# A change to a kernel

A Trainium2 kernel in raw Bass. Each change is traced through the code before it is run; then its result is given, and at the end why.

## The inputs

From the reference program:

~~~python
D_MODEL = 1024
BATCH = 1
SEQ = 512
DEPTH = 4
DEC_BATCH = 8
DEC_SEQ = 8
PAST_LEN = 1024
PAGE_SIZE = 128
N_MIXERS = 3
N_A_LAYERS = (DEPTH + 2) // 3
N_B_LAYERS = (DEPTH + 1) // 3
N_C_LAYERS = DEPTH // 3
A_HEAD = 64
A_HEADS = D_MODEL // A_HEAD
A_DECAY_LORA = 64
A_ICLR_LORA = 64
A_GATE_LORA = 128
A_GN_EPS = 64e-5
A_N_MIX = 6
B_HEAD = 64
B_HEADS = D_MODEL // B_HEAD
Q_BLOCK = 128
C_WIDTH = 3
D_FF = 2816
FFN_WIDTH = 3
RMS_EPS = 1e-6
POOL_NUM = 5
POOL_DEN = 4
kernel_name = "hybrid_rwkv7_fox_shortconv_convffn_step"
~~~

The reference program's inputs, by name, type and shape:

~~~text
x_prompt: float32 [1, 512, 1024]
x_sample: float32 [8, 8, 1024]
state_wkv: float32 [2, 8, 16, 64, 64]
state_shift: float32 [2, 8, 1024]
cache_k: float32 [1, 80, 128, 16, 64]
cache_v: float32 [1, 80, 128, 16, 64]
cache_logf: float32 [1, 80, 128, 16]
state_conv_mix: float32 [1, 8, 2, 1024]
state_conv_ffn: float32 [4, 8, 2, 2816]
page_table: int32 [8, 8]
norm_mix_g: float32 [4, 1024]
norm_ffn_g: float32 [4, 1024]
a_mu: float32 [2, 6, 1024]
a_w_rkv: float32 [2, 3, 1024, 1024]
a_w0: float32 [2, 1024]
a_w1: float32 [2, 1024, 64]
a_w2: float32 [2, 64, 1024]
a_a0: float32 [2, 1024]
a_a1: float32 [2, 1024, 64]
a_a2: float32 [2, 64, 1024]
a_g1: float32 [2, 1024, 128]
a_g2: float32 [2, 128, 1024]
a_k_k: float32 [2, 1024]
a_k_a: float32 [2, 1024]
a_r_k: float32 [2, 16, 64]
a_lnx_g: float32 [2, 1024]
a_lnx_b: float32 [2, 1024]
a_w_out: float32 [2, 1024, 1024]
b_w_in: float32 [1, 1024, 4112]
b_f_bias: float32 [1, 16]
b_q_norm_g: float32 [1, 64]
b_k_norm_g: float32 [1, 64]
b_w_out: float32 [1, 1024, 1024]
c_w_in: float32 [1, 1024, 3072]
c_conv_w: float32 [1, 3, 1024]
c_w_out: float32 [1, 1024, 1024]
f_w_up: float32 [4, 1024, 5632]
f_conv_w: float32 [4, 3, 2816]
f_conv_b: float32 [4, 2816]
f_w_down: float32 [4, 2816, 1024]
~~~

## The kernel

This version passes the check below. Parts that the changes do not touch are left out, as marked.

~~~python
from contextlib import ExitStack
import numpy as np
import concourse.bass as bass
from concourse import mybir
F32 = mybir.dt.float32
F32R = mybir.dt.float32r
I32 = mybir.dt.int32
ALU = mybir.AluOpType
ACT = mybir.ActivationFunctionType
AX = mybir.AxisListType
P = 128
D = 1024
KD = D // P
TP = 512
NS, TS = 8, 8
TSN = NS * TS
T = TP + TSN
# ... lines 18 to 23 left out
RAWS, SPL = 4, 2
# ... lines 25 to 31 left out
class Map:
    def __init__(self, at):
        self.at = at
    def take(self, n):
        at = self.at
        self.at += (n + 31) // 32 * 32
        return at
def params(depth=DEPTH):
    cols, at = {}, 0
# ... lines 41 to 53 left out
def const_columns():
    where, at = {}, 0
    for name, w in (("ones", P), ("ident", P), ("heads", P), ("neg", P), ("identr", P), ("negr", P), ("m8", TSN),
                    ("seq", NS), ("negn", NS * TS), ("qm", TS), ("hs", 30), ("h16", 16), ("s64", TSN), ("hq4", 4),
                    ("qa", 4 * TS)):
        where[name] = (at, w)
        at += w
# ... lines 61 to 67 stand in the diff
NCK = TP // CT
DECAY = float(np.exp(-0.5))
GN_EPS = 64e-5
def mask_columns():
    where, at = {}, 0
    for name, w in (("d0", CT), ("dt0", CT), ("et0", CT), ("ak0", CT), ("r0", CT), ("d1", CT), ("dt1", CT),
                    ("ak1", CT), ("r1", CT), ("ist", CT), ("seqm", NS), ("scan1", TP), ("scan0", TP)):
        where[name] = (at, w)
        at += w
    return where, at
MASKS, NMASK = mask_columns()
def build_program(nc, I, O, mixers=MIXERS):
    depth = len(mixers)
    PC, NPAR = params()
    ctx = ExitStack()
    with ctx:
        m = Map((nc.sbuf_base + 31) // 32 * 32)
# ... lines 85 to 91 left out
        xh_at = m.at
# ... lines 93 to 102 left out
        f = Map(big)
# ... lines 104 to 115 left out
        assert f.at <= nc.sbuf_usable_end, (f.at, nc.sbuf_usable_end)
        xt = at("xt", [2, T], F32, misc)
        b = Map(big)
# ... lines 119 to 141 left out
        assert b.at <= nc.sbuf_usable_end, (b.at, nc.sbuf_usable_end)
        kv_ = Map(xh_at)
# ... lines 144 to 147 left out
        assert kv_.at <= xh_at + 8 * KD * T
        def flat3(t):
            return t[:].rearrange("p a b -> p (a b)")
        a = Map(big)
        rkv = at("rkv", [3 * KD, T], F32, a.take(12 * KD * T))
        at_xn, at_dx = a.take(4 * KD * T), a.take(4 * KD * T)
        xn, dx = at("xn", [KD, T], F32, at_xn), at("dx", [KD, T], F32, at_dx)
# ... lines 155 to 164 left out
        assert a.at <= misc
        a1 = Map(misc)
        zz, csum, pprev, pinv, kraw, kn = (
            at("a_" + k, [n, NCK, CT], F32, a1.take(4 * n * TP)) for k, n in
            (("zz", 2), ("csum", 1), ("pprev", 1), ("pinv", 1), ("kraw", 1), ("kn", 1)))
        sst = at("a_sst", [2, 64], F32, a1.take(512))
        xb, ust = at("a_xb", [64], F32, a1.take(256)), at("a_ust", [64], F32, a1.take(256))
        assert a1.at <= at_rstd, a1.at - misc
        a2 = Map(at_rstd + 4 * T)
        lora2 = at("lora2", [2 * D], F32, a2.take(8 * D))
# ... lines 175 to 181 stand in the diff
                "vst")}
            sl["ar"] = at(f"ar{s_}", [NCK, 2, CT], F32, w.take(8 * TP))
            if s_:
                plus = sl["m4"]
                ar3 = at("ar3", [NCK, 2, CT], F32, where + 4 * 4 * TP)
                for k in ("m2", "m3", "m4"):
                    sl[k] = slots[0][k]
# ... lines 189 to 198 stand in the diff
        def pst(b, lo=0, hi=T):
            return ps[:, tile_cols(b) + lo:tile_cols(b) + hi]
        STAT = 2
        s_const, s_r2 = sem("s_const"), sem("s_r2")
        s_raw = [sem(f"s_raw{i}") for i in range(RAWS)]
        s_hi, s_lo = sem("s_hi"), sem("s_lo")
        s_mm = sem("s_mm")
        s_ev = [sem("s_ev0"), sem("s_ev1")]
# ... lines 207 to 221 left out
        (a_ld, a_xn, a_dx, a_sh, a_w2, a_z, a_k1, a_k2, a_zz, a_kn, a_sg, a_cs, a_cm, a_kr, a_kv, a_kk, a_ex,
# ... lines 223 to 231 left out
        plan, c, n = {}, 0, 0
        conv0, hist_of, rows, loads = {}, {}, 0, 0
        NRES = 0
        NCONST = 3
# ... lines 236 to 242 stand in the diff
                names += [("in", 24, 24)]
            if kind != "n":
                names += [("out", 8, 8)]
            names += [("up", 44, 44), ("down", 24, 8)]
            for name, nch, ntile in names:
                ph = Ph()
                ph.c0, ph.nch, ph.n0, ph.ntile = c, nch, n, ntile
# ... lines 250 to 252 left out
                if name == "up" or (kind, name) == ("c", "in"):
                    conv0[layer, name], hist_of[layer, name] = rows, loads
                    rows, loads = rows + (KF if name == "up" else KD), loads + 1
                plan[layer, name] = ph
# ... lines 257 to 260 left out
        for layer, (kind, _) in enumerate(mixers):
            if kind != "n":
                n_norm[layer, "mix"] = q
                q += 1
                if kind == "a":
                    row0[layer, "mix"] = r0
                    r0 += len(MIX) * KD
# ... lines 268 to 272 left out
            if kind == "b":
# ... lines 274 to 278 left out
        def norm_behind(layer, name):
            nxt = (layer, "ffn") if name == "out" else (layer + 1, "mix")
            if nxt not in raw_norm:
                return None
# ... lines 283 to 288 stand in the diff
                if not isinstance(i, int) or c >= RAWS:
                    sp.wait_ge(s_lo, i * RAWS + c - RAWS + 1)
                src = I["w"][c] if isinstance(i, int) else I["w"][bass.ds(i * RAWS + c, 1)].rearrange("o p c -> p (o c)")
                sp.dma_start(raw[:, c % RAWS], src.rearrange("p (k c) -> p k c", c=P)).then_inc(s_raw[c % RAWS], 16)
            c = first
            while c < min(RAWS, last):
                load(c)
                c += 1
            n = (last - c) // RAWS
# ... lines 298 to 302 left out
            while c < last:
                load(c)
                c += 1
        def split_hi(act, c, i=0, step=0):
# ... lines 307 to 309 left out
            if c >= SPL:
                act.wait_ge(s_mm, i * step + c - SPL + 1)
            act.activation(wh[:, c % SPL], raw[:, c % RAWS], ACT.Copy).then_inc(s_hi, 1)
# ... lines 313 to 318 left out
        def chunk_mm(pe, c, n, rh, rl, k0=0, nk=CH, first=True, last=True, i=0, cstep=0, nstep=0, row_ready=None,
# ... lines 320 to 323 left out
            for k in range(nk):
# ... lines 325 to 328 left out
                for a in range(2):
                    out = pst(n % 2, a * HT, (a + 1) * HT)
# ... lines 331 to 334 left out
                    mm = pe.matmul(out, w_l, rhs_h, start=False, stop=(last and k == nk - 1))
                if row_used is not None and k < nk - 1:
                    mm.then_inc(row_used, 1)
            mm.then_inc(s_mm, 1)
# ... lines 339 to 342 left out
        def norm_act(act, q, to):
            act.activation(warm[:], eps[:], ACT.Sqrt)
            act.wait_ge(s_squ, KD + q * (2 + KD))
            act.activation(to[:], pst(STAT), ACT.Sqrt, bias=eps[:], scale=1.0 / D).then_inc(s_rs, 1)
        def raw_hi(act, g, k, i=0):
# ... lines 348 to 350 left out
            act.activation(xh[:, bass.ds(i * 4 + k, 1)], x[:, bass.ds(i * 4 + k, 1)], ACT.Copy,
# ... lines 352 to 369 left out
        def add_squares(pe, b, ready, start=False, stop=False):
            pe.wait_ge(s_sq, ready)
            for a in range(2):
                mm = pe.matmul(pst(STAT, a * HT, (a + 1) * HT), ones, sq[:, b, a * HT:(a + 1) * HT],
                               start=start, stop=stop)
            mm.then_inc(s_squ, 1)
        def rounds(eng, n, ph, flat_=False):
            if flat_ or ph.c0 + ph.nch == NCHUNK:
                yield from range(n)
            else:
                with eng.Fori(0, n) as i:
                    yield i
        def res_act(act, ph, per, g=None, place=None, lead=None):
            r = ph.res
            act.wait_ge(s_squ, squ0(r))
            act.activation(sq[:, 1], con[:, 0:T], ACT.Copy, scale=0.0).then_inc(s_sq, 1)
            for i in rounds(act, 2, ph, place is not None or lead is not None):
                for j in range(4):
                    if lead is not None and i * 4 + j == 0:
                        lead()
                    for e in range(per - 1):
                        split_hi(act, ph.c0 + per * j + e + 2, i, 4 * per)
# ... lines 392 to 395 left out
                    n = ph.n0 + j
# ... lines 397 to 402 left out
                    split_hi(act, ph.c0 + per * j + per + 1, i, 4 * per)
        def res_dve(dve, ph, per, g=None, place=None, flat_=False):
            for i in rounds(dve, 2, ph, place is not None or flat_):
                for j in range(4):
                    for e in range(per - 1):
                        split_lo(dve, ph.c0 + per * j + e + 2, i, 4 * per)
# ... lines 409 to 412 left out
                    dve.wait_ge(s_mm, i * 4 * per + ph.c0 + per * (j + 1))
# ... lines 414 to 458 left out
        def up_act(act, layer):
            ph = plan[layer, "up"]
            fb, fw, up = PC["fb", layer], PC["fw", layer], conv0[layer, "up"]
            with act.Fori(0, KF // 2) as i:
                for u in range(2):
# ... lines 464 to 473 left out
                    act.activation(hh[:, bass.ds(i * 2 + u, 1)], one(hf[:]), ACT.Copy).then_inc(s_hh, 1)
        def up_dve(dve, layer):
            ph = plan[layer, "up"]
            fw, up = PC["fw", layer], conv0[layer, "up"]
            with dve.Fori(0, KF // 2) as i:
                for u in range(2):
                    c, n, p = ph.c0 + 2 * u, ph.n0 + 2 * u, up + u
                    dve.wait_ge(s_mm, i * 4 + c + 1)
# ... lines 482 to 496 left out
                    dve.wait_ge(s_mm, i * 4 + c + 2)
# ... lines 498 to 527 left out
        def convmix_act(act, layer):
            ph, fw, r0 = plan[layer, "in"], PC["cw", 0], conv0[layer, "in"]
            with act.Fori(0, 2) as i:
                for j in range(4):
                    c, n, r, u = ph.c0 + 3 * j, ph.n0 + 3 * j, r0 + j, j % 2
# ... lines 533 to 535 left out
                    act.activation(conv[:, u, 2:GW], gate[:, u, 0:GW - 2], ACT.Copy,
# ... lines 537 to 539 left out
                    act.activation(hh[:, bass.ds(i * 4 + j, 1)], one(hf[:]), ACT.Copy).then_inc(s_hh, 1)
        def convmix_dve(dve, layer):
            ph, fw, r0 = plan[layer, "in"], PC["cw", 0], conv0[layer, "in"]
            with dve.Fori(0, 2) as i:
                for j in range(4):
                    c, n, r, u = ph.c0 + 3 * j, ph.n0 + 3 * j, r0 + j, j % 2
                    dve.wait_ge(s_mm, i * 12 + c + 1)
                    dve.tensor_tensor(sq[:, u], pst(n % 2), rs2[:], ALU.mult).then_inc(s_ev[n % 2], 1)
                    split_lo(dve, c + 2, i, 12)
                    dve.wait_ge(s_mm, i * 12 + c + 2)
                    dve.wait_ge(s_pad, i * 4 + r + 1)
                    dve.wait_ge(s_ev[n % 2], i * 6 + turns(n) + 1)
                    for part in range(2):
                        mul = dve.tensor_tensor(hist(gate[:, u], part), tok(sq[:, u], part),
                                                tok(pst((n + 1) % 2), part), ALU.mult)
# ... lines 555 to 567 left out
                    dve.wait_ge(s_mm, i * 12 + c + 3)
                    dve.wait_ge(s_sr, i * 4 + r + 1)
                    for part in range(2):
                        mul = dve.tensor_tensor(tok(hf[:], part), hist(conv[:, u], part),
                                                tok(pst((n + 2) % 2), part), ALU.mult)
# ... lines 573 to 577 left out
        def rows_pe(pe, ph, q, e, per):
            for c in range(per):
                if c == 0:
                    first_chunk(pe, ph.c0, ph.n0, q, e)
                else:
                    chunk_mm(pe, ph.c0 + c, ph.n0 + c, xh, xl)
            with pe.Fori(0, ph.nch // per - 1) as i:
                for c in range(per, 2 * per):
                    chunk_mm(pe, ph.c0 + c, ph.n0 + c, xh, xl, i=i, cstep=per, nstep=per)
        def bank(n, w=512):
# ... lines 588 to 591 left out
        def a_norm_act(act, layer, j):
# ... lines 593 to 595 left out
            act.activation(rstd[:], pst(STAT), ACT.Sqrt, bias=eps[:], scale=1.0 / D).then_inc(s_rs, 1)
# ... lines 597 to 626 left out
        def mix_rows_dve(dve, layer, j, n):
# ... lines 628 to 631 left out
            for k in range(KD):
                if k >= 2 or n:
                    dve.wait_ge(s_xl, r0 + k - 1)
                mu = PC["mu", j] + MIX[n][1] * KD + k
# ... lines 636 to 640 left out
        def mix_rows_act(act, layer, j, n):
            r0 = row0[layer, "mix"] + n * KD
            for k in range(KD):
                act.wait_ge(s_xt, r0 + k + 1)
                if n and k < KD - 1:
                    act.wait_ge(a_row, ((len(MIX) - 1) * j + n - 1) * (KD - 1) + k + 1)
                elif n:
# ... lines 648 to 654 stand in the diff
                for k in range(ph.nch):
# ... lines 656 to 661 stand in the diff
        def mix_chunk_dve(dve, j, ph, n, name, k):
            split_lo(dve, ph.c0 + k + 2)
            if name == "v" and k == 2:
                parts = (knt[:, 0:64], knt[0:64, 64:80])
                dve.wait_ge(a_kr, 5 * j + 2)
# ... lines 667 to 671 left out
        def mix_chunk_act(act, j, ph, n, name, k):
            m_ = ph.n0 + k
            split_hi(act, ph.c0 + k + 2)
            act.wait_ge(s_mm, ph.c0 + k + 1)
            if name == "g1":
                op = act.activation(sg[:], pst(m_ % 2), ACT.Sigmoid)
            elif name == "w1":
                op = act.activation(la[0:64], pst(m_ % 2)[0:64], ACT.Tanh)
            elif name == "a1":
                op = act.activation(la[64:P], pst(m_ % 2)[64:P], ACT.Copy)
            else:
                if name == "k":
                    kk = PC["kk", j] + k
# ... lines 685 to 691 stand in the diff
                act.activation(knt[:, 0:64], bank(7, 64), ACT.Sqrt).then_inc(a_kr, 1)
                act.activation(knt[0:64, 64:80], bank(7)[0:64, 64:80], ACT.Sqrt).then_inc(a_kr, 1)
        def key_squares(pe, j, k):
            pe.wait_ge(a_k2, KD * j + k + 1)
# ... lines 696 to 701 left out
        def mix_pe(pe, layer, j, n):
            name = MIX[n][0]
            ph = plan[layer, name]
            r0 = row0[layer, "mix"] + n * KD
            for k in range(ph.nch):
                chunk_mm(pe, ph.c0 + k, ph.n0 + k, xh, xl, row_ready=(s_xl, r0 + 1) if k == 0 else None,
                         row_used=a_row if k == ph.nch - 1 and n + 1 < len(MIX) else None)
                if name == "k" and k:
# ... lines 710 to 715 stand in the diff
                self.gb = gb
                self.ar = ars[c % 3]
            def cnt(self, n, k):
                return n * (NBAT * self.j + self.c) + k
            def own(self, which, k):
                n, ns = COUNTS[which]
                return AHEAD[which] * (self.j + 1) + (KD * n + ns) * self.j + n * self.c + k
            def tile(self, n, k):
                return n * (KD * self.j + self.c) + k
            def at(self, first):
                return slice(first + self.c, first + self.c + 1)
            def row(self, t, first):
                if self.prompt:
                    return t[:, self.at(first), 0:TP].rearrange("p o (c t) -> p (o c) t", t=CT)
                return t[:, first:first + KD, TP:T]
            def per(self, c0):
                if self.prompt:
                    return par[:, self.at(c0)].to_broadcast([P, TP]).rearrange("p (c t) -> p c t", t=CT)
                return par[:, c0:c0 + KD].unsqueeze(2).to_broadcast([P, KD, CT])
        def flat(t):
            return t.rearrange("p a b -> p (a b)")
        def after(eng, s, v):
            if v > 0:
                eng.wait_ge(s, v)
# ... lines 740 to 756 left out
        def gn_mean(pe, G):
            pe.wait_ge(a_oe, G.cnt(1, 1) + 1)
            pe.matmul(bank(G.gb), heads, G.row(rkv, 0), start=True, stop=True).then_inc(a_g, 1)
# ... lines 760 to 783 left out
        def root(act, part, w):
            act.activation(part, part, ACT.Sqrt, bias=gneps[0:w], scale=1.0 / 64).then_inc(a_kr, 1)
# ... lines 786 to 794 left out
        def finish_row(dve, j, n, b):
            finish(dve, j, n, rkv[:, n, 0:TP], rkv[:, KD + n, 0:TP], bank(b))
        def row_hi(act, j, n):
            act.wait_ge(a_ga, NF * j + n + 1)
            act.activation(ohi[:, n, 0:TP], rkv[:, n, 0:TP], ACT.Copy).then_inc(a_gh, 1)
        def row_lo(dve, j, n):
            dve.wait_ge(a_gh, NF * j + n + 1)
            dve.tensor_tensor(olo[:, n, 0:TP], rkv[:, n, 0:TP], ohi[:, n, 0:TP].bitcast(F32), ALU.subtract)\
                .then_inc(a_gl, 1)
        NF = KD + 1
        def prep_pe(pe, B, G, k):
# ... lines 806 to 825 left out
                return
            if k == 2:
                after(pe, a_bon, B.cnt(1, 0))
                if G:
# ... lines 830 to 835 stand in the diff
                    for b_, r in zip((7, 5), HEADS):
                        left = w2s[r] if B.prompt else lora2[r, p * P:(p + 1) * P]
                        mm = pe.matmul(bank(b_)[:, w * p:w * (p + 1)], left, la[r, cols_], start=True, stop=True)
                        if w * (p + 1) == TP:
# ... lines 840 to 848 left out
        def gn_centre(dve, G):
            z = bank(G.gb).rearrange("p (c t) -> p c t", t=CT)
            dve.wait_ge(a_g, G.cnt(1, 1))
            row = G.row(rkv, 0)
            dve.scalar_tensor_tensor(row, z, -1.0 / 64, row, ALU.mult, ALU.add).then_inc(a_gc, 1)
        def gn_gated(dve, G):
            z, j = bank(G.gb).rearrange("p (c t) -> p c t", t=CT), G.j
            o_, b_ = G.row(rkv, 0), G.row(rkv, KD)
# ... lines 857 to 868 left out
        def prep_dve(dve, B, G, k):
# ... lines 870 to 872 left out
            if G and k == 9 and not B:
                dve.wait_ge(a_kr, 5 * G.j + 3)
# ... lines 875 to 903 left out
            if k == 9:
                row = B.row(rkv, KD)
# ... lines 906 to 919 left out
            if k == 10:
                dve.wait_ge(a_kh, B.cnt(2, 2))
                if B.prompt:
                    rk = PC["rk", j] + B.c
                    dve.scalar_tensor_tensor(t3, B.row(rkv, 0), par[:, rk:rk + 1], kh[:, 0], ALU.mult, ALU.mult)\
                        .then_inc(a_rk, 2)
                else:
                    dve.tensor_tensor(t3, B.row(rkv, 0), kh[:, 0], ALU.mult).then_inc(a_rk, 1)
                    dve.wait_ge(a_rk, B.cnt(2, 1))
                    dve.tensor_tensor(t3, t3, B.per(PC["rk", j]), ALU.mult).then_inc(a_rk, 1)
            if k == 13:
# ... lines 931 to 936 stand in the diff
            if k == 18:
                dve.wait_ge(a_ex, B.cnt(3, 3))
                dve.tensor_tensor(B.ar[:, :, 1], B.row(rkv, 0), sl["p"][:], ALU.mult).then_inc(a_ar, 1)
        def half_tanh(act, B, out, first):
# ... lines 941 to 947 left out
        def gn_square(act, G):
            act.wait_ge(a_gc, G.cnt(1, 1))
            act.activation(pinv[:, 0], G.row(rkv, 0), ACT.Square).then_inc(a_gs, 1)
        def gn_sums(act, G):
            act.wait_ge(a_gq, G.cnt(1, 1))
            if G.prompt:
                b_, v_ = (t.rearrange("p (b h) -> p b h", h=16)[:, :, 2 * G.c:2 * G.c + 2]
                          for t in (bank(G.gb, 64), gvt[:, 0:64]))
                act.activation(v_, b_, ACT.Copy).then_inc(a_ge, 1)
            else:
                act.activation(gvt[0:TSN, 64:80], bank(G.gb)[0:TSN, 64:80], ACT.Copy).then_inc(a_ge, 1)
        def prep_act(act, B, G, k):
# ... lines 960 to 992 left out
        def prep_pool(pool, B, G, k):
# ... lines 994 to 1109 left out
        def inv_pe(pe, B, k, part):
# ... lines 1111 to 1129 left out
            for p in range(4 * part, 4 * part + 4):
# ... lines 1131 to 1138 left out
                if "r4" in names:
                    mm = l_pe(pe, Bat(B.j, B.c + 1), p)
# ... lines 1141 to 1143 left out
        def inv_act(act, B, k, part):
            sl, inv, of = slots[B.s], steps_of(B.prompt), slice(4 * part, 4 * part + 4)
            for name in rounds_of(B.prompt)[k]:
                _, _, bk, how, _, to, _ = inv[name]
                if how == "copy":
# ... lines 1149 to 1151 left out
                    act.activation(sl[to][:, of], half_of(bk, part), ACT.Copy).then_inc(a_e, 1)
        def inv_dve(dve, B, k, part):
# ... lines 1154 to 1173 left out
            if "r4" in names:
                l_dve(dve, Bat(B.j, B.c + 1), part)
        def inv_pool(pool, B, k, part):
# ... lines 1177 to 1181 left out
            if k == 2 and part == 1 and B.prompt:
                after(pool, a_e, B.own("e", copies_of(True).index(("d2t", 1)) + 1))
                pool.tensor_tensor(plus[:], sl["m4"][:], mview("ist").unsqueeze(1).to_broadcast([P, NCK, CT]),
                                   ALU.add).then_inc(a_p1, 1)
        def chain_pe(pe, B, g, part):
            sl, n = slots[B.s], B.tile(NCK, g + 1)
            out, x_, s_ = bank(4)[:, g * CT:(g + 1) * CT], bank(6, CT), bank(6)[:, CT:2 * CT]
# ... lines 1189 to 1210 left out
            if part == 2:
                after(pe, a_ue, n)
                for r in HEADS:
                    if g:
                        pe.matmul(s_[r], mview("ist")[r], was[r], start=True, stop=False)
                    pe.matmul(s_[r], sl["ktok"][r, g], sl["vst"][r, g], start=(g == 0), stop=False)
                for r in HEADS:
                    mm = pe.matmul(s_[r], sl["btok"][r, g], ust[r], start=False, stop=True)
# ... lines 1219 to 1222 left out
        def chain_act(act, B, g, part):
            sl, n = slots[B.s], B.tile(NCK, g + 1)
            if part == 0:
                act.wait_ge(a_cx, n)
                act.activation(xb[:], bank(6, CT), ACT.Copy).then_inc(a_xe, 1)
            if part == 1:
                act.wait_ge(a_cu, n)
                act.activation(ust[:], bank(6)[:, 2 * CT:3 * CT], ACT.Copy).then_inc(a_ue, 1)
            if part == 2:
                act.wait_ge(a_cs2, n)
                to = sst[:, (g + 1) % 2:(g + 1) % 2 + 1] if g < NCK - 1 else wkvo[:, B.at(0)]
                act.activation(to, bank(6)[:, CT:2 * CT].unsqueeze(1), ACT.Copy, scale=sl["p"][:, g, CT - 1:CT])\
                    .then_inc(a_s, 1)
                if g == NCK - 1:
                    act.wait_ge(a_co, n)
                    act.activation(B.row(rkv, 0), bank(4).rearrange("p (c t) -> p c t", t=CT), ACT.Copy)\
                        .then_inc(a_oe, 1)
        def no_chain(eng, B, g, part):
            pass
        NPREP = 19
        CHAIN_AT = [1 + q for q in range(3 * NCK)]
        PREP_AT = [26 * k // 21 if k < NPREP - 1 else 2 * len(ROUNDS) - 1 for k in range(NPREP)]
        assert len(ROUNDS) == len(INV_8) and PREP_AT[-1] > CHAIN_AT[-1]
        LAST_AT = [0, 1, 2, 2, 2, 2, 4, 5, 5, 6, 6, 7] + [8 + q for q in range(2 * KD)]
        def half(eng, inv_step, chain_part, prep_piece, inv, chain, prep, gn, late=None):
            for k in range(len(ROUNDS)):
                for part in range(2):
                    inv_step(eng, inv, k, part)
                    if chain:
                        for q, pos in enumerate(CHAIN_AT):
                            if pos == 2 * k + part:
                                chain_part(eng, chain, q // 3, q % 3)
                    for piece, pos in enumerate(PREP_AT if prep else LAST_AT):
                        if pos == 2 * k + part:
# ... lines 1257 to 1266 stand in the diff
                     Bat(j, c - 2) if c >= 2 else None, states_in if c == KD - 1 else None)
            seq(eng, j, Bat(j, KD, 7))
        def ssv(p):
            return rkv[:, 2 * KD + p, 0:TP]
        def pair_cols(b, w):
            return bank(b).rearrange("p (c w t) -> p c w t", w=2, t=CT)[:, :, w]
        def seq_pe(pe, j, B):
            sl, last = slots[0], Bat(j, KD - 1, 7)
# ... lines 1275 to 1300 left out
            pe.wait_ge(a_gd, last.cnt(2, 0))
            pe.wait_ge(a_gt, NF * j + KD - 1)
            gn_mean(pe, last)
            for p in range(KD // 2, KD):
                old_states(p)
            gn_squares(pe, last)
# ... lines 1307 to 1313 left out
            pe.wait_ge(a_ge, last.cnt(1, 1))
            gn_gate(pe, last)
# ... lines 1316 to 1335 left out
            pe.wait_ge(a_gd, last.cnt(2, 2))
# ... lines 1337 to 1351 left out
        def seq_dve(dve, j, B):
            last = Bat(j, KD - 1, 7)
# ... lines 1354 to 1356 left out
            gn_centre(dve, last)
            dve.wait_ge(a_qX, j + 1)
            dve.tensor_copy(flat(xbq[:, 0]), bank(2)).then_inc(a_qxb, 1)
            gn_gated(dve, last)
            dve.wait_ge(a_kr, 5 * j + 4)
# ... lines 1362 to 1369 left out
            dve.wait_ge(a_kr, 5 * (j + 1))
            dve.reciprocal(gvt[0:TSN, 64:80], gvt[0:TSN, 64:80]).then_inc(a_kv, 1)
            gn_gated(dve, B)
            rows_ = [t[:, n:n + KD, TP:T] for t, n in ((rkv, 0), (rkv, KD))]
# ... lines 1374 to 1380 left out
        def seq_act(act, j, B):
            last = Bat(j, KD - 1, 7)
            act.wait_ge(a_qx, 2 * j + 1)
            act.activation(xtq[:, 0, 0:4], pair_cols(0, 0), ACT.Copy).then_inc(a_qxt, 1)
            after(act, a_bk, NBAT * 2 * (j + 1))
            gn_square(act, last)
            act.wait_ge(a_qx, 2 * j + 2)
            act.activation(xtq[:, 0, 4:8], pair_cols(1, 0), ACT.Copy).then_inc(a_qxt, 1)
            gn_sums(act, last)
            act.wait_ge(a_ge, last.cnt(1, 1))
            root(act, late(gvt), P)
            act.wait_ge(a_qU, j + 1)
            act.activation(flat(usq[:, 0]), bank(3), ACT.Copy).then_inc(a_qus, 1)
            act.wait_ge(a_qo, j + 1)
            for n in range(2):
                oe = act.activation(rkv[:, 4 * n:4 * n + 4, TP:T], pair_cols(n, 1), ACT.Copy)
# ... lines 1397 to 1403 left out
            act.activation(ohi[:, :, TP:T], rkv[:, 0:KD, TP:T], ACT.Copy).then_inc(a_gh, 1)
        def seq_pool(pool, j, B):
# ... lines 1406 to 1410 left out
            pool.wait_ge(a_e, B.own("e", copies_of(False).index(("vst", 1)) + 1))
# ... lines 1412 to 1418 left out
                ends = sl["p"][:, p].rearrange("p (q t) -> p q t", t=TS)[:, :, TS - 1:TS].to_broadcast([P, NS, 64])
                row = ssv(p).rearrange("p (q i) -> p q i", i=64)
                pool.tensor_tensor(row, row, ends, ALU.mult).then_inc(a_qmu, 1)
        def a_pe(pe, layer, j):
# ... lines 1423 to 1429 stand in the diff
                if k == 0:
                    pe.wait_ge(a_gl, NF * (j + 1))
            def before_sums():
                pe.wait_ge(a_qad, KD * (j + 1))
            res_pe(pe, plan[layer, "out"], 1, ohi, olo, None, None, norm_behind(layer, "out"), None,
# ... lines 1435 to 1441 stand in the diff
                act.dma_start(rkv[:, 2 * KD:, 0:TP], I["wkv"][j].rearrange("p k q i -> p k (q i)"))\
                    .then_inc(a_out, 16)
            rwkv(act, j, inv_act, chain_act, prep_act, first_none, seq_act, states_in)
            act.wait_ge(a_s, NCK * KD * (j + 1) + 1)
# ... lines 1446 to 1448 left out
            def states_out():
                act.wait_ge(a_qmu, KD * (j + 1))
                act.dma_start(O["wkvs"][j].rearrange("p k q i -> p k (q i)"), rkv[:, 2 * KD:, 0:TP])\
                    .then_inc(a_out, 16)
            res_act(act, plan[layer, "out"], 1, norm_behind(layer, "out"), None, states_out)
            act.wait_ge(a_out, 64 * (j + 1))
# ... lines 1455 to 1467 stand in the diff
            ph = plan[layer, "qkvg"]
            for u in range(NQ):
                c, n = ph.c0 + 2 * u, ph.n0 + 2 * u
                split_hi(act, c + 2)
# ... lines 1472 to 1477 left out
                act.activation(rn[:, u % 2], pst(3), ACT.Sqrt, bias=eps[:], scale=1.0 / 64).then_inc(b_hrt, 1)
# ... lines 1479 to 1481 left out
        def proj_dve(dve, layer):
            ph = plan[layer, "qkvg"]
# ... lines 1484 to 1489 left out
            for u in range(NQ):
                c, n = ph.c0 + 2 * u, ph.n0 + 2 * u
                dve.wait_ge(s_mm, c + 1)
                dve.tensor_tensor(qk[:, u], pst(n % 2), rstdb[:], ALU.mult).then_inc(s_ev[n % 2], 1)
# ... lines 1494 to 1496 left out
                dve.wait_ge(s_mm, c + 2)
                dve.tensor_tensor(vg[:, u], pst((n + 1) % 2), rstdb[:], ALU.mult).then_inc(s_ev[(n + 1) % 2], 1)
                split_lo(dve, c + 3)
            head_norm(NQ - 1)
        def proj_pe(pe, layer):
            ph = plan[layer, "qkvg"]
            for u in range(NQ):
                c, n = ph.c0 + 2 * u, ph.n0 + 2 * u
# ... lines 1505 to 1512 left out
                for a in range(2):
                    mm = pe.matmul(pst(3, a * HT, (a + 1) * HT), heads, qn[:, u % 2, a * HT:(a + 1) * HT],
                                   start=True, stop=True)
                mm.then_inc(b_hsm, 1)
        def forget_act(act, layer):
            ph = plan[layer, "f"]
            split_hi(act, ph.c0 + 2)
            t = qn[0:16, 0]
            act.wait_ge(s_ev[ph.n0 % 2], turns(ph.n0) + 1)
# ... lines 1522 to 1530 left out
            act.activation(fq[:].rearrange("p a b -> p (a b)"), bank(4, 64), ACT.Copy, scale=-1.0).then_inc(b_fe, 1)
            act.wait_ge(b_ft, 6)
            act.activation(nlf[64:80], bank(7)[64:80], ACT.Copy).then_inc(b_nl, 1)
        def forget_dve(dve, layer):
            ph = plan[layer, "f"]
            dve.wait_ge(s_mm, ph.c0 + 1)
            dve.tensor_tensor(lf[0:16], pst(ph.n0 % 2)[0:16], rstdb[0:16], ALU.mult).then_inc(s_ev[ph.n0 % 2], 1)
            split_lo(dve, ph.c0 + 2)
# ... lines 1539 to 1547 left out
        def forget_pe(pe, layer):
            ph = plan[layer, "f"]
            chunk_mm(pe, ph.c0, ph.n0, xh, xl)
# ... lines 1551 to 1589 left out
        def fox_sp(sp, layer, done):
            first, last = plan[layer, "qkvg"].c0 + 2 * KD, plan[layer, "out"].c0 + SPL + RAWS
            weights_in(sp, done, first + RAWS)
            sp.wait_ge(s_mm, plan[layer, "qkvg"].c0 + 1)
# ... lines 1594 to 1605 left out
            sp.wait_ge(s_mm, plan[layer, "f"].c0 + 1)
# ... lines 1607 to 1792 left out
        def fox_act(act):
# ... lines 1794 to 1796 left out
            def values(i):
                act.wait_ge(b_vtp, i + 1)
                act.activation(vts_of(i).rearrange("p a b -> p (a b)"), bank(2), ACT.Copy).then_inc(b_vts, 1)
# ... lines 1800 to 1827 left out
            act.activation(vtn[0:TSN], ps[0:TSN, 2560:2560 + D], ACT.Copy).then_inc(b_f, 1)
# ... lines 1829 to 1848 left out
            for k in range(KD):
                act.activation(xh[:, k], qk[:, k], ACT.Copy).then_inc(b_oxh, 1)
        def fox_dve(dve):
# ... lines 1852 to 1893 left out
            def queries(s):
# ... lines 1895 to 1904 left out
                c0 = CONS["negn"][0] + s * TS
# ... lines 1906 to 1963 left out
        def fox_pool(pool, layer):
            pool.wait_ge(s_mm, plan[layer, "f"].c0 + 1)
# ... lines 1966 to 1987 left out
        def _(pe):
# ... lines 1989 to 1991 left out
            for layer, (kind, idx) in enumerate(mixers):
                if kind == "a":
                    a_pe(pe, layer, idx)
                if kind == "b":
# ... lines 1996 to 1998 left out
                    res_pe(pe, plan[layer, "out"], 1, xh, xl, None, (b_oxl, 1), norm_behind(layer, "out"),
                           in_place[layer])
                if kind == "c":
                    rows_pe(pe, plan[layer, "in"], n_norm[layer, "mix"], raw_norm[layer, "mix"], 12)
                    res_pe(pe, plan[layer, "out"], 1, hh, hl,
                           (s_hl, conv0[layer, "in"] + KD), g=norm_behind(layer, "out"))
                rows_pe(pe, plan[layer, "up"], n_norm[layer, "ffn"], raw_norm[layer, "ffn"], 4)
                res_pe(pe, plan[layer, "down"], len(down_chunks()), hh, hl,
# ... lines 2007 to 2015 left out
        def _(act):
# ... lines 2017 to 2026 left out
            for layer, (kind, idx) in enumerate(mixers):
                if kind in "ab" and hist_done(layer):
                    act.wait_ge(s_co, 16 * hist_done(layer))
                if kind == "a":
                    a_act(act, layer, idx)
                if kind == "b":
# ... lines 2033 to 2036 left out
                    res_act(act, plan[layer, "out"], 1, norm_behind(layer, "out"), in_place[layer])
                if kind == "c":
# ... lines 2039 to 2042 left out
                    res_act(act, plan[layer, "out"], 1, norm_behind(layer, "out"))
# ... lines 2044 to 2047 left out
                res_act(act, plan[layer, "down"], len(down_chunks()), norm_behind(layer, "down"))
            last = plan[depth - 1, "down"]
            for n in range(last.n0 + KD - 2, last.n0 + KD):
# ... lines 2051 to 2054 left out
            if ("b", 0) in mixers:
                act.wait_ge(b_out, 48)
        @block.vector
        def _(dve):
# ... lines 2059 to 2063 left out
            for n, (s, by) in enumerate(((b_ex, 2), (b_pt, 2), (b_og, 1), (b_pts, 3), (b_sex, 1),
# ... lines 2065 to 2070 left out
            for layer, (kind, idx) in enumerate(mixers):
                if kind == "a":
                    a_dve(dve, layer, idx)
                if kind == "b":
# ... lines 2075 to 2078 left out
                    res_dve(dve, plan[layer, "out"], 1, norm_behind(layer, "out"), in_place[layer])
                if kind == "c":
# ... lines 2081 to 2084 left out
                    res_dve(dve, plan[layer, "out"], 1, norm_behind(layer, "out"))
                norm_dve(dve, n_norm[layer, "ffn"], rstd)
                up_dve(dve, layer)
                res_dve(dve, plan[layer, "down"], len(down_chunks()), norm_behind(layer, "down"))
        @block.gpsimd
        def _(pool):
            for layer, (kind, idx) in enumerate(mixers):
                if kind == "a":
                    a_pool(pool, layer, idx)
                if kind == "b":
                    fox_pool(pool, layer)
                if kind == "c":
# ... lines 2097 to 2105 left out
def tiles(w):
    k, m = w.shape
    return np.asarray(w).reshape(k // P, P, m // P, P).transpose(2, 1, 0, 3)
def pack(a):
    w = np.zeros((sum(KINDS[k] + FFN_CHUNKS for k, _ in MIXERS), P, CH, P), np.float32)
    at = 0
    def put(*chunks):
        nonlocal at
        for c in chunks:
            w[at, :, 0:c.shape[1]] = c
# ... lines 2116 to 2126 stand in the diff
            for n in range(2 * KD):
                put(t[n], t[2 * KD + n])
            put(*tiles(np.concatenate([a["b_w_in"][j, :, 4 * D:], np.zeros((D, P - 16), np.float32)], 1)))
            put(*tiles(a["b_w_out"][j]))
        else:
            t = tiles(a["c_w_in"][j])
            for n in range(KD):
                put(t[KD + n], t[2 * KD + n], t[n])
            put(*tiles(a["c_w_out"][j]))
        t = tiles(a["f_w_up"][layer])
        for n in range(KF):
            put(t[n], t[KF + n])
        t = tiles(a["f_w_down"][layer])
        for n in range(KD):
            put(*[t[n][:, k:k + nk] for k, nk in down_chunks()])
    where, npar = params()
    par = np.zeros((P, npar), np.float32)
    def put_par(name, n, v):
        v = cols(v)
        par[:, where[name, n]:where[name, n] + v.shape[1]] = v
    for layer in range(DEPTH):
# ... lines 2148 to 2158 left out
    par[0:16, where["fbias", 0]] = np.asarray(a["b_f_bias"][0])
# ... lines 2160 to 2174 left out
def constants():
# ... lines 2176 to 2178 left out
    values = dict(
        ones=np.ones((P, P)), ident=p == f,
        heads=p // 64 == f // 64,
        neg=np.where(f > p, NEG, 0),
        identr=(p + 64) % P == f,
        negr=np.where(f > (p + 64) % P, NEG, 0),
        m8=(p // TS == tok2 // TS) & (p <= tok2),
        seq=p // TS == f[:, 0:NS],
        negn=np.where((p // TS == tok2 // TS) & (p % TS <= tok2 % TS), 0, NEG),
# ... lines 2188 to 2195 left out
        at, w = CONS[name]
        c[:, at:at + w] = v
    return c
def masks():
# ... lines 2200 to 2202 left out
    for n, block, chunk in ((0, SB, CT), (1, TS, TS)):
        near, within = t // block == u // block, t // chunk == u // chunk
        values |= {f"d{n}": (t > u) & near, f"dt{n}": (u > t) & near, f"ak{n}": (u > t) & within,
                   f"r{n}": (t <= u) & within,
                   f"scan{n}": np.broadcast_to(np.arange(TP) % chunk != 0, (P, TP))}
    values["et0"] = (u > t) & (t // SB != u // SB)
    for name, v in values.items():
        at, w = MASKS[name]
# ... lines 2211 to 2222 left out
def kernel(**inputs):
# ... lines 2224 to 2227 left out
    ins = {k: nc.dram_tensor(f"in_{k}", a.shape, mybir.dt.from_np(a.dtype), kind="ExternalInput").ap()
           for k, a in arrays.items()}
    outs = {k: nc.dram_tensor(f"out_{k}", shape, mybir.dt.from_np(np.dtype(dt)), kind="ExternalOutput").ap()
# ... lines 2231 to 2248 left out
~~~

## The check

Each version is built for the chip and then run in the instruction-level simulator with its race detector on. The run must end, and the outputs must be finite and agree with the reference within bounds. A version can fail by a data race, a semaphore race, a deadlock, NaN or inf, wrong values, a read of memory that it has not written, or a refusal by the build. The simulator fills memory that was never written with NaN and refuses most reads of bytes that still belong to an earlier tile.

## Change 1, to the kernel above

~~~diff
--- before.py
+++ after.py
@@ -61,7 +61,7 @@
     return where, at
 CONS, NCON = const_columns()
 NEG = -1e30
-MIX = [("r", 0), ("k", 2), ("v", 3), ("g1", 5), ("w1", 1), ("a1", 4)]
+MIX = [("r", 0), ("g1", 5), ("w1", 1), ("a1", 4), ("k", 2), ("v", 3)]
 CT = 64
 SB = 16
 NBAT = KD + 1
@@ -175,7 +175,7 @@
         msk = at("msk", [NMASK - TP], F32, a2.take(4 * (NMASK - TP)))
         assert a2.at <= nc.sbuf_usable_end, (a2.at, nc.sbuf_usable_end)
         slots = []
-        for s_, where in enumerate((xh_at, at_xn)):
+        for s_, where in enumerate((at_xn, xh_at)):
             w = Map(where)
             sl = {k: at(f"{k}{s_}", [NCK, CT], F32, w.take(4 * TP)) for k in (
                 "bst", "kst", "p", "m1", "m2", "m3", "m4", "m5", "m6", "et", "aak", "arb", "ark", "ktok", "btok",
@@ -189,10 +189,10 @@
             assert w.at <= where + 8 * KD * T, w.at
             slots.append(sl)
         ars = [ar3, slots[1]["ar"], slots[0]["ar"]]
-        q_ = Map(at_xn)
+        q_ = Map(xh_at)
         uq, vq = (at(k, [KD, NS, 64], F32, q_.take(4 * KD * NS * 64)) for k in ("uq", "vq"))
         xtq, xbq, usq = csum, kn, kraw
-        assert q_.at <= at_xn + 8 * KD * T
+        assert q_.at <= xh_at + 8 * KD * T
         ps = ctx.enter_context(nc.psum_tensor("ps", [P, 8 * 512], F32))
         def tile_cols(b):
             return b * 1024 + 512 - HT
@@ -236,7 +236,7 @@
         for layer, (kind, idx) in enumerate(mixers):
             names = []
             if kind == "a":
-                names += [("r", 8, 8), ("k", 8, 8), ("v", 8, 8), ("g1", 1, 1), ("w1", 1, 1), ("a1", 1, 1)]
+                names += [("r", 8, 8), ("g1", 1, 1), ("w1", 1, 1), ("a1", 1, 1), ("k", 8, 8), ("v", 8, 8)]
             elif kind == "b":
                 names += [("qkvg", 32, 32), ("f", 1, 1)]
             elif kind == "c":
@@ -283,6 +283,7 @@
             return PC["gm" if nxt[1] == "mix" else "gf", nxt[0]], raw_norm[nxt]
         def turns(n):
             return n // 2 + 1
+        row_end = {idx: plan[layer, "v"].c0 + KD for layer, (kind, idx) in enumerate(mixers) if kind == "a"}
         block = ctx.enter_context(nc.Block())
         def weights_in(sp, first, last):
             def load(c, i=0):
@@ -648,7 +649,7 @@
                     before = plan[layer, MIX[n - 1][0]]
                     act.wait_ge(s_mm, before.c0 + before.nch)
                 act.activation(xh[:, k], xt[:, k % 2], ACT.Copy).then_inc(s_xh, 1)
-        def mixes(eng, layer, j, mix_rows, chunk):
+        def mixes(eng, layer, j, mix_rows, chunk, prep_piece):
             mix_rows(eng, layer, j, 0)
             for n, (name, _) in enumerate(MIX):
                 ph = plan[layer, name]
@@ -656,6 +657,7 @@
                     if k == ph.nch - 1 and n + 1 < len(MIX):
                         mix_rows(eng, layer, j, n + 1)
                     chunk(eng, j, ph, n, name, k)
+                    among(eng, j, name, k, prep_piece)
         def hs2():
             at_ = CONS["hs"][0] + 14
             return con[:, at_:at_ + 2]
@@ -685,7 +687,7 @@
                     if k >= 2:
                         act.wait_ge(a_kn, KD * j + k - 1)
                     act.activation(sq[:, k % 2], pst(m_ % 2), ACT.Square, scale=par[:, kk:kk + 1]).then_inc(a_k2, 1)
-                op = act.activation(rkv[:, n * KD + k], pst(m_ % 2), ACT.Copy)
+                op = act.activation(rkv[:, "rkv".index(name) * KD + k], pst(m_ % 2), ACT.Copy)
             op.then_inc(s_ev[m_ % 2], 1)
             if name == "v" and k == 1:
                 act.wait_ge(a_kn, KD * (j + 1))
@@ -710,6 +712,7 @@
                     key_squares(pe, j, k - 1)
                 if name == "v" and k == 0:
                     key_squares(pe, j, KD - 1)
+                among(pe, j, name, k, prep_pe)
         class Bat:
             def __init__(self, j, c, gb=5):
                 self.j, self.c, self.prompt, self.s = j, c, c < KD, c % 2
@@ -830,6 +833,8 @@
                     pe.wait_ge(a_gc, G.cnt(1, 1))
                 if B.prompt:
                     pe.wait_ge(a_w2, B.tile(1, 1))
+                if B.c == 0:
+                    pe.wait_ge(a_kr, 5 * B.j + 2)
                 for p in range(2 if B.prompt else KD):
                     w = TP // 2 if B.prompt else CT
                     cols_ = slice(w * p, w * (p + 1)) if B.prompt else slice(TP, T)
@@ -931,6 +936,8 @@
                 dve.wait_ge(a_bo, B.cnt(1, 1))
                 dve.tensor_tensor(B.row(rkv, KD), z, B.row(rkv, 2 * KD), ALU.mult).then_inc(a_bon, 1)
                 after(dve, a_co, B.tile(NCK, -2 * NCK))
+                if B.c == 0:
+                    dve.wait_ge(s_mm, row_end[B.j])
                 dve.wait_ge(a_ex, B.cnt(3, 2))
                 dve.scalar_tensor_tensor(B.ar[:, :, 0], kraw[:, 0], -1.0, pprev[:, 0], ALU.mult, ALU.mult)\
                     .then_inc(a_ar, 1)
@@ -1257,10 +1264,13 @@
                             prep_piece(eng, prep, gn, piece)
                     if late and 2 * k + part == 17:
                         late()
+        V_AT = {2: (0, 1, 2), 3: (3, 4), 4: (5, 6, 7, 8), 5: (9, 10, 11), 6: (12,), 7: range(13, NPREP)}
+        def among(eng, j, name, k, prep_piece):
+            if name == "v":
+                for piece in V_AT.get(k, ()):
+                    prep_piece(eng, Bat(j, 0), None, piece)
         def rwkv(eng, j, inv_step, chain_part, prep_piece, first, seq, states_in=None):
             fns = (inv_step, chain_part, prep_piece)
-            for k in range(NPREP):
-                prep_piece(eng, Bat(j, 0), None, k)
             first(eng, Bat(j, 0))
             for c in range(KD + 1):
                 half(eng, *fns, Bat(j, c), Bat(j, c - 1) if c else None, Bat(j, c + 1) if c < KD else None,
@@ -1423,7 +1433,7 @@
             for n in range(len(MIX)):
                 mix_pe(pe, layer, j, n)
             for n in range(2):
-                last = plan[layer, MIX[-1][0]].n0 - n
+                last = plan[layer, MIX[-1][0]].n0 + KD - 1 - n
                 pe.wait_ge(s_ev[last % 2], turns(last) + 1)
             rwkv(pe, j, inv_pe, chain_pe, prep_pe, first_pe, seq_pe)
             def lead(k):
@@ -1435,7 +1445,7 @@
                    lead, before_sums)
         def a_act(act, layer, j):
             a_norm_act(act, layer, j)
-            mixes(act, layer, j, mix_rows_act, mix_chunk_act)
+            mixes(act, layer, j, mix_rows_act, mix_chunk_act, prep_act)
             def states_in():
                 act.wait_ge(a_m, Bat(j, KD - 1).own("m", 2 * ROUNDS.index(("p16", "vst")) + 2))
                 act.wait_ge(a_bon, NBAT * j + KD)
@@ -1455,13 +1465,14 @@
         def a_dve(dve, layer, j):
             dve.tensor_scalar(half16[:], par[:, PC["w0", j]:PC["w0", j] + 2 * KD], 0.5, None, ALU.mult)
             a_norm_dve(dve, layer, j)
-            mixes(dve, layer, j, mix_rows_dve, mix_chunk_dve)
-            dve.wait_ge(s_mm, plan[layer, MIX[-1][0]].c0 + 1)
+            mixes(dve, layer, j, mix_rows_dve, mix_chunk_dve, prep_dve)
             rwkv(dve, j, inv_dve, no_chain, prep_dve, first_dve, seq_dve)
             res_dve(dve, plan[layer, "out"], 1, norm_behind(layer, "out"), None, True)
         def a_pool(pool, layer, j):
             pool.wait_ge(s_mm, plan[layer, MIX[-1][0]].c0 + 1)
             pool.wait_ge(a_ld, 64 * (j + 1))
+            for k in range(KD):
+                among(pool, j, "v", k, prep_pool)
             rwkv(pool, j, inv_pool, no_chain, prep_pool, first_none, seq_pool)
         NQ = 2 * KD
         def proj_act(act, layer):
@@ -2116,11 +2127,12 @@
             at += 1
     for layer, (kind, j) in enumerate(MIXERS):
         if kind == "a":
-            for n in range(3):
-                put(*tiles(a["a_w_rkv"][j, n]))
+            put(*tiles(a["a_w_rkv"][j, 0]))
             put(*tiles(a["a_g1"][j]))
             lora = tiles(np.concatenate([a["a_w1"][j], a["a_a1"][j]], 1))
             put(*lora, *lora)
+            for n in range(1, 3):
+                put(*tiles(a["a_w_rkv"][j, n]))
             put(*tiles(a["a_w_out"][j]))
         elif kind == "b":
             t = tiles(a["b_w_in"][j, :, 0:4 * D])
~~~

### Trace

1. Hunks in order.
- `MIX` becomes r, g1, w1, a1, k, v.
- Slot 0 moves to `at_xn` (over xn/dx). Slot 1, with `ar3` and `plus`, moves to `xh_at` (over xh/xl). `uq, vq` move to `xh_at` with the same bound.
- The `plan` names follow the new order.
- `row_end[idx]` is new: v's `c0 + KD`, a value of `s_mm`.
- `mixes` and `mix_pe` call `among` after each chunk.
- The rkv row index becomes `"rkv".index(name)`.
- `prep_pe` waits on `a_kr` 5j+2 for batch 0. `prep_dve` waits on `row_end` before the first write of `B.ar`.
- `V_AT` and `among` replace the 19-piece loop in `rwkv`.
- The s_ev wait in `a_pe` uses `n0 + KD - 1 - n`. `a_dve` loses its s_mm wait. `a_pool` runs its pieces through `among`.
- `pack` reorders the chunks.

2. Do weights, plan and MIX agree? `pack` puts r (8 chunks), g1 (1), lora twice (w1, a1), then `for n in range(1, 3)` k and v. The plan gives n0: r 0, g1 8, w1 9, a1 10, k 11, v 19, so 27 tiles as before. Coefficients are indexed by `MIX[n][1]`, and each pair stayed intact. `"rkv".index` gives r 0, k 1, v 2, the old positions. All agree.

3. Are all pieces issued once? `V_AT` lists 0-2, 3-4, 5-8, 9-11, 12 and 13-18: nineteen pieces, in order, at v chunks 2 to 7. The pool loop over k in 0..7 issues the same list. `among`, `V_AT` and `prep_*` are closures called only from the block bodies at the end, after their definitions. `Bat` holds `j` and `c`, so `row_end[B.j]` resolves.

4. Does slot 0 over xn/dx get written while v's mix rows still read them? `mix_rows(eng, layer, j, n + 1)` for v runs at the last chunk of k. Pieces start after v chunk 2. ACT has then passed `act.wait_ge(s_mm, ph.c0 + k + 1)`, so a v matmul over all rows has finished, which needs all of xh and xl. DVE reads xn/dx in its own earlier instructions, and its wait on `a_kr` at v, k = 2, ahead of piece 0, covers them, since ACT raises that behind its `s_mm` wait for a v chunk. The pool waits for `s_mm` at `MIX[-1]` c0+1, now v's first chunk, which also needs every row. xt at `misc` overlaps zz and the start of csum; its readers produce xh and xl, so the same wait covers it.

5. PE still reads xh/xl through v chunk 7, and `ar3` now lies there: where + 8192 bytes, 4096 long. Batch 0 uses `ars[0]`, which is ar3. The first printed write is `B.ar[:, :, 0]` in piece 13, behind `dve.wait_ge(s_mm, row_end[B.j])`, meaning v chunk 7 has completed. Piece 18 writes the other half later on DVE. Does this wait lock? PE issues chunk 7 before its pieces 13-18, and chunk 7 needs only splits from k = 5 and the evacuation of tile 24 at k = 5. No cycle.

6. Slot 1 proper is first written in prep of batch 1, in `half` with c = 0. ACT has by then waited on v chunk 7 in `mix_chunk_act`, and DVE on row_end. The pool's first slot 1 write is in left-out lines; `plus` waits on `a_e` from ACT, which closes that one.

7. The removed `dve.wait_ge(s_mm, plan[layer, MIX[-1][0]].c0 + 1)` also told DVE that ACT had evacuated r, k and v. What replaces it? In `mix_chunk_dve` at v, k = 2 stands `dve.wait_ge(a_kr, 5 * j + 2)`, ahead of piece 0. ACT raises that after evacuating v row 1. The Trainium skill's PSUM page calls ScalarE's queue strict FIFO, and this later completion stands behind the evacuation of r row 0, k row 0 and v row 0. Batch 0 in `Bat(j, 0)` is a prompt batch and reads only row 0 of each.

8. PE formerly waited on the last two `s_ev` turns before any prep, which covered `la`. Now `la[r, cols_]` is read within v. The added `pe.wait_ge(a_kr, 5 * B.j + 2)` stands in front of those matmuls; ACT evacuates w1 and a1 before it evacuates any k row, so it covers both halves of `la`. The same wait guards bank 7, where key squares were collected: ACT's two Sqrt reads of `bank(7)` carry those increments. For ACT to reach them it waits on `a_kn` KD(j+1), from `key_squares(pe, j, KD - 1)` at v chunk 0, before PE piece 2 at chunk 2. No deadlock.

9. PSUM: `pst(0)` covers columns 224-799 (banks 0, 1) and `pst(1)` 1248-1823 (banks 2, 3). Printed prep matmuls use banks 7 and 5. Bank 5 shares STAT's columns 2272-2847, last read by `a_norm_act` long before. `bank(4)` and `bank(6)` belong to the chain, which starts after mixing. The page on PSUM raises a collision only for one bank and quadrant, so the projection and prep keep apart as far as printed.

10. The end of mixing: `plan["v"].n0 + KD - 1 - n` gives tiles 26 and 25, with `turns` 14 and 13. These are the last two evacuations, so banks 0-3 are free for the inverse. `a_row` counting uses n and len(MIX) only; five rounds of seven remain. k is still directly followed by v, so `key_squares` and a_kn keep their order.

11. Does the swap hurt the tail? Batch 8 uses slot 0 at `at_xn`, and `uq, vq` take over slot 1's place at `xh_at`, the same pairing as before. `raw_hi` writes xh during the out projection; those chunks follow PE's seq reads in program order, and matmuls complete in order. DVE writes of the following FFN over `at_xn` come behind ACT's `act.wait_ge(a_qmu, KD * (j + 1))`, through out splits and s_mm. The addresses of `ohi` and `olo` are in left-out lines. The printed lines do not show them inside either region.

12. The pool's start wait, v chunk 0, guarantees through PE's bank reuse only evacuations up to tile 17, k row 6. That covers r and k row 0, but not v row 0. Whether a pool piece reads a v row stands in left-out lines; no printed line does so.

13. Could a piece now block a chunk? All engines share one `V_AT`, so a wait on an equal or earlier piece meets only earlier chunks elsewhere. PE piece 2 waits `a_w2`, whose producer is not printed; the pool issues its pieces with no chunk between, and ACT's and DVE's piece 2 stand at the same chunk. No printed cycle.

14. Weighing: no certain fault was found. The riskiest new access is DVE's write of ar3 over xh/xl, closed by `dve.wait_ge(s_mm, row_end[B.j])`; next is PE's read of `la` and reuse of bank 7, closed by the a_kr wait. What remains is a race in unprinted pool or overlay lines. The forecast is a pass.

Verdict before the run: it passes the check (chance of passing: 70 in 100).

### Result

The version passed the check. It also gave the right result on a Trainium2 chip.

## Why change 1 passed

A near version failed with a data race:

~~~text
PsumBankConflict: PSUM bank conflict (core 0): PE WRITE(ps) and the earlier Activation READ(ps) both use PSUM bank 0, partitions 64-95, and nothing orders them: the earlier instruction is Activation instruction #135 and engine PE is only synchronized with Activation instructions through #134.
Prior Instruction I-28287 : ACT Activation wait:S[s_mm]>=27 out=[dt.float32@rkv_101_set+13248:[[13824, 128], [1, 576]]] in=[dt.float32@ps_set+224:[[4096, 128], [1, 576]], 0, 1, 0] func=ActivationFunctionType.Copy  update:S[s_ev0]++1
[cut]
~~~

From that version to this one:

~~~diff
--- before.py
+++ after.py
@@ -1434,5 +1434,5 @@
                 mix_pe(pe, layer, j, n)
             for n in range(2):
-                last = plan[layer, MIX[-1][0]].n0 - n
+                last = plan[layer, MIX[-1][0]].n0 + KD - 1 - n
                 pe.wait_ge(s_ev[last % 2], turns(last) + 1)
             rwkv(pe, j, inv_pe, chain_pe, prep_pe, first_pe, seq_pe)
~~~

The tight spot is the end of mixing, where PE leaves the projection tiles and `rwkv` starts writing the PSUM banks they used. Rule, from the PSUM page: two engines must not be in one bank and quadrant at once. The message applies it.

The old line `plan[layer, MIX[-1][0]].n0 - n` was right while a1, a single tile, came last: n0 is 26, giving tiles 26 and 25. With v last, n0 is 19, so the same line names tiles 19 and 18, each turn 10 of its semaphore. ACT had evacuated those long before. The passing version adds `KD - 1`, which restores tiles 26 and 25: their `turns` are 14 and 13, and with the `+ 1` of the wait PE waits for `s_ev[0]` at 15 and `s_ev[1]` at 14.

The near version's message shows what this prevents. The prior ACT read waits for `s_mm` 27, starts at PSUM column 224 (`pst(0)`), writes `rkv` at 13248 = 23 × 576, which is v row 7, and increments `s_ev0`. It is therefore the evacuation of tile 26. PE's order with ACT reaches only #134, and the read is #135. The printed part of the message does not name the conflicting PE instruction; it is likely an early matmul of `rwkv` in bank 0. The kernel before the change was protected by the same wait with a1 as last tile.

The trace in hindsight. The forecast was right. Step 10 decided it: it counts tiles 26 and 25 with turns 14 and 13, exactly the wait the near version lacks. Step 14 called the `ar3` write the riskiest access, while the run shows that the tile wait was a line whose loss fails. Steps 6, 11, 12 and 13 rested partly on left-out pool, overlay or producer lines. The pass settles those doubts for the simulator, and the chip run gave the right result.

To carry over. When the order of phases changes, recompute each wait that finds the last tile from a phase's first tile, because a phase of one tile hides the missing length.
